# A change to a kernel

A Trainium2 kernel in Tile. Each change is traced through the code before it is run; then its result is given, and at the end why.

## The inputs

From the reference program:

~~~python
D_MODEL = 1024
BATCH = 1
SEQ = 512
DEPTH = 2
ATT_HEADS = 8
ATT_KV_GROUPS = 2
ATT_HPG = ATT_HEADS // ATT_KV_GROUPS
HEAD_DIM = 64
D_ATT = ATT_HEADS * HEAD_DIM
D_KV = ATT_KV_GROUPS * HEAD_DIM
N_BRANCH = 3
CMP_LEN = 32
CMP_STRIDE = 16
CMP_HIDDEN = 256
SLC_BLOCK = 64
SLC_TOPN = 16
WINDOW = 512
Q_BLOCK = 128
SEL_FORCE = 1.0e4
REL_BUCKETS = 32
REL_MAX_DIST = 128
GMLP_GROUPS = 4
GMLP_GROUP_DIM = 64
D_GMLP = GMLP_GROUPS * GMLP_GROUP_DIM
GMLP_CHUNK = 128
SSM_HEADS = 4
SSM_HEAD_DIM = 64
D_SSM = SSM_HEADS * SSM_HEAD_DIM
SSM_GROUPS = 2
SSM_STATE = 128
SSM_CONV = 4
SSM_CHUNK = 256
D_XBC = D_SSM + 2 * SSM_GROUPS * SSM_STATE
D_MIX = D_ATT + D_GMLP + D_SSM
D_ATT_IN = D_ATT + 6 * D_KV + ATT_HEADS * N_BRANCH
D_GMLP_IN = 2 * D_GMLP
D_SSM_IN = D_SSM + D_XBC + SSM_HEADS
D_IN = D_ATT_IN + D_GMLP_IN + D_SSM_IN
D_FF = 2816
N_SUB = 3
ALPHA = (2 * DEPTH) ** 0.25
BETA = (8 * DEPTH) ** -0.25
LN_EPS = 1e-5
kernel_name = "hybrid_nsa_gmlp_ssd_macaron_deepnorm"
~~~

The reference program's inputs, by name, type and shape:

~~~text
x: float32 [1, 512, 1024]
c: float32 [1, 1024]
rel_bias: float32 [32, 8]
ada_w: float32 [2, 1024, 9216]
ada_b: float32 [2, 9216]
ln_g: float32 [2, 3, 1024]
ln_b: float32 [2, 3, 1024]
ffn_w1: float32 [2, 2, 1024, 2816]
ffn_w3: float32 [2, 2, 1024, 2816]
ffn_w2: float32 [2, 2, 2816, 1024]
w_in: float32 [2, 1024, 2844]
w_out: float32 [2, 1024, 1024]
cmp_pe: float32 [2, 2, 32, 64]
cmp_w1: float32 [2, 2, 2048, 256]
cmp_b1: float32 [2, 2, 256]
cmp_w2: float32 [2, 2, 256, 64]
gmlp_ln_g: float32 [2, 256]
gmlp_ln_b: float32 [2, 256]
gmlp_ws: float32 [2, 4, 128, 128]
gmlp_bs: float32 [2, 4, 128]
ssm_conv_w: float32 [2, 4, 768]
ssm_conv_b: float32 [2, 768]
ssm_dt_bias: float32 [2, 4]
ssm_a_log: float32 [2, 4]
ssm_d: float32 [2, 4]
ssm_norm_g: float32 [2, 256]
~~~

## The kernel

This version passes the check below. Parts that the changes do not touch are left out, as marked.

~~~python
import math
from contextlib import ExitStack
import numpy as np
import concourse.bass as bass
import concourse.tile as tile
from concourse import mybir
from concourse._compat import with_exitstack
F32 = mybir.dt.float32
F32R = mybir.dt.float32r
AF = mybir.ActivationFunctionType
ALU = mybir.AluOpType
PSUM = bass.MemoryType.PSUM
DRAM = bass.MemoryType.DRAM
D = 1024
T = 512
DEPTH = 2
NF = 22
HF = 11
ALPHA = (2 * DEPTH) ** 0.25
EPS = 1e-5
NEG = -1.0e30
GC = 0.044715
GS = math.sqrt(2.0 / math.pi)
NTILE = 18
CA = 284
RES = 4
BLANE = 640
QORDER = (3, 2, 1, 0)
@with_exitstack
def kernel_body(ctx: ExitStack, tc: tile.TileContext, a: dict, out: bass.AP,
                             subs=((0, 0), (0, 1), (0, 2), (1, 0), (1, 1), (1, 2))):
    nc = tc.nc
    V, S, G, PE = nc.vector, nc.scalar, nc.gpsimd, nc.tensor
    const = ctx.enter_context(tc.tile_pool(name="const", bufs=1))
    wp = ctx.enter_context(tc.tile_pool(name="wp", bufs=5))
    bp = ctx.enter_context(tc.tile_pool(name="bp", bufs=8))
    sp = {k: ctx.enter_context(tc.tile_pool(name=f"sp_{k}", bufs=n))
          for k, n in (("s", 16), ("T", 5), ("P", 8), ("q", 3))}
    t4 = ctx.enter_context(tc.tile_pool(name="t4", bufs=4))
    t1 = ctx.enter_context(tc.tile_pool(name="t1", bufs=1))
    psp = {k: ctx.enter_context(tc.tile_pool(name=f"ps_{k}", bufs=n, space=PSUM))
           for k, n in (("A", 4), ("H", 2), ("O", 2))}
    dram = ctx.enter_context(tc.tile_pool(name="dram", bufs=1, space=DRAM))
    count = [0]
    def nm(s):
        count[0] += 1
        return f"{s}_{count[0]}"
    def slab(s, pool="s", dt=F32):
        return sp[pool].tile([128, 512], dt, tag=pool, name=nm(s))
    def big(s):
        return bp.tile([128, 1024], F32, tag="b", name=nm(s))
    def tiny(s, n, dt=F32):
        rot = s in ("mx", "sm", "fc", "st", "mv", "rs", "nr", "gst", "ss")
        return (t4 if rot else t1).tile([128, n], dt, tag=f"t_{s}", name=nm(s))
    def bank(k, s):
        return psp[k].tile([128, 512], F32, tag=k, name=nm(s))
    def load(dst, src):
        nc.sync.dma_start(dst, src)
    def bcast_row(src, n):
        return bass.AP(tensor=src.tensor, offset=src.offset, ap=[[0, 128], [1, n]])
    def raw_t(src, n=1024):
        raw = wp.tile([128, 1024], F32, tag="raw", name=nm("raw"), bufs=4)
        load(raw[:, :n], src)
        return raw
    def wsplit(src, n=1024, gain=None):
        raw = raw_t(src, n)
        if gain is not None:
            V.tensor_mul(raw, raw, gain)
        hi = wp.tile([128, 1024], F32R, tag="hi", name=nm("whi"))
        S.copy(hi[:, :n], raw[:, :n])
        lo = wp.tile([128, 1024], F32R, tag="lo", name=nm("wlo"))
        V.tensor_sub(lo[:, :n], raw[:, :n], hi[:, :n].bitcast(F32))
        return hi, lo
    def mm3(o, lh, ll, rh, rl, first, last):
        PE.matmul(o, lh, rh, start=first, stop=False)
        PE.matmul(o, lh, rl, start=False, stop=False)
        PE.matmul(o, ll, rh, start=False, stop=last)
    cst = const.tile([128, 512], F32, name="cst")
    load(cst, a["cst"])
    ident = cst[:, 0:128]
    tri = cst[:, 128:256]
    trio = cst[:, 128:512]
    ones = const.tile([128, 128], F32, name="ones")
    V.memset(ones, 1.0)
    ones_r = const.tile([128, 128], F32R, name="ones_r")
    V.tensor_copy(ones_r, ones)
    mhalf = const.tile([128, 8], F32, name="mhalf")
    V.memset(mhalf, -0.5)
    mrec = const.tile([128, 1], F32, name="mrec")
    V.memset(mrec, -1.0 / D)
    csil = const.tile([128, 8], F32, name="csil")
    x_sb = const.tile([128, 4, 1024], F32, name="x_sb")
    hT_hi = const.tile([128, 4, 8, 128], F32R, name="hT_hi")
    hT_lo = const.tile([128, 4, 8, 128], F32R, name="hT_lo")
# ... lines 95 to 97 left out
    S.activation(c_th, c_in, AF.Tanh, scale=0.5)
    V.scalar_tensor_tensor(c_th, c_th, 1.0, c_in, op0=ALU.add, op1=ALU.mult)
    V.tensor_scalar(csil, c_th, 0.5, None, op0=ALU.mult)
    def ada_acc(l, s, j):
        acc = big("acc")
        G.memset(acc, 0.0)
        col = (s * 3 + j) * D
        load(acc[0:1, :], a["ada_b"][l:l + 1, col:col + D])
        for k in range(8):
            raw = raw_t(a["ada_w"][l, k * 128:(k + 1) * 128, col:col + D])
            V.scalar_tensor_tensor(acc, raw, csil[:, k:k + 1], acc, op0=ALU.mult, op1=ALU.add)
            yield acc
    def ada_sum(acc, finish):
        hi = wp.tile([128, 1024], F32R, tag="hi", name=nm("ahi"))
        S.copy(hi, acc)
        lo = wp.tile([128, 1024], F32R, tag="lo", name=nm("alo"))
        V.tensor_sub(lo, acc, hi.bitcast(F32))
        for q in range(2):
            ps = bank("O", "adaps")
            sl = slice(q * 512, (q + 1) * 512)
            PE.matmul(ps, ones_r, hi[:, sl], start=True, stop=False)
            PE.matmul(ps, ones_r, lo[:, sl], start=False, stop=True)
            finish(sl, ps)
    mods = {}
    def ada_row(l, s, j):
        d = dram.tile([1, 1024], F32, tag=nm("mod"), name=nm("mod"))
        for acc in ada_acc(l, s, j):
            yield
        def keep(sl, ps):
            S.copy(acc[0:1, sl], ps[0:1, :])
        ada_sum(acc, keep)
        load(d, acc[0:1, :])
        mods[l, s, j] = d
    def mod_bcast(dst, key):
        load(dst, bcast_row(mods[key][0], 1024))
    def mod_cols(dst, key):
        src = mods[key]
        load(dst, bass.AP(tensor=src.tensor, offset=src.offset, ap=[[1, 128], [128, 8]]))
    def gate_par(l, s, P):
        g = P["G"] = big("G")
        mod_bcast(g, (l, s, 2))
        w = 1.0 if s == 1 else 0.25
        V.tensor_scalar(g, g, 1.0, w, op0=ALU.add, op1=ALU.mult)
    def norm_par(l, s, P):
        P["lg"], P["lb"] = big("lg"), big("lb")
        load(P["lg"], bcast_row(a["ln_g"][l, s], 1024))
        load(P["lb"], bcast_row(a["ln_b"][l, s], 1024))
    def next_par(l, s, nl, ns, P):
        GA = P["GA"] = big("GA")
        mod_bcast(GA, (nl, ns, 1))
        V.scalar_tensor_tensor(GA, GA, 1.0, P["lg"], op0=ALU.add, op1=ALU.mult)
        BB = P["BB"] = tiny("BB", 8)
        sc, sh = tiny("scc", 8), tiny("shc", 8)
        load(BB, a["lnb_c"][l, s])
        mod_cols(sc, (nl, ns, 1))
        mod_cols(sh, (nl, ns, 0))
        V.scalar_tensor_tensor(BB, sc, 1.0, BB, op0=ALU.add, op1=ALU.mult)
        V.tensor_add(BB, BB, sh)
    def turn(b, v, banks):
        tiles = []
        for q in range(2):
            ps = bank(banks[q], "hps")
            for i in range(4):
                k = 4 * q + i
                PE.transpose(ps[:, i * 128:(i + 1) * 128], v[:, k * 128:(k + 1) * 128], ident)
            tiles.append(ps)
        return tiles
    def spread(b, tiles, BB):
        for q in range(2):
            t = slab("hsum", "q")
            t3 = t.rearrange("p (k t) -> p k t", k=4)
            V.tensor_tensor(t3, tiles[q].rearrange("p (k t) -> p k t", k=4),
                            BB[:, 4 * q:4 * q + 4].unsqueeze(2).to_broadcast([128, 4, 128]), op=ALU.add)
            hh = hT_hi[:, b, 4 * q:4 * q + 4, :]
            S.copy(hh, t3)
            V.tensor_sub(hT_lo[:, b, 4 * q:4 * q + 4, :], t3, hh.bitcast(F32))
    def rsqrt(dst, src, scale, eps, n):
        V.tensor_scalar(dst, src, scale, eps, op0=ALU.mult, op1=ALU.add)
        G.tensor_tensor(dst, dst, mhalf[:, :n], op=ALU.pow)
    def residual(b, y, first, sums=None):
        for q in range(2):
            x = x_sb[:, b, q * 512:(q + 1) * 512]
            if first:
                V.scalar_tensor_tensor(x, x, ALPHA, y[q], op0=ALU.mult, op1=ALU.add)
            else:
                V.tensor_tensor_reduce(out=x, in0=y[q], in1=x, scale=1.0, scalar=0.0, op0=ALU.add, op1=ALU.add,
                                       accum_out=sums[:, q:q + 1])
    def post_norm(b, y, P, last, banks):
        x = x_sb[:, b, :]
        st = tiny("st", 4)
        residual(b, y, False, st)
        mv = tiny("mv", 4)
        V.scalar_tensor_tensor(mv[:, 0:1], st[:, 0:1], st[:, 1:2], mrec, op0=ALU.add, op1=ALU.mult)
        z = big("z")
        S.activation(z, x, AF.Square, bias=mv[:, 0:1], accum_out=mv[:, 1:2])
        rsqrt(mv[:, 2:3], mv[:, 1:2], 1.0 / D, EPS, 1)
        G.tensor_mul(mv[:, 3:4], mv[:, 0:1], mv[:, 2:3])
        S.activation(z, x, AF.Identity, bias=mv[:, 3:4], scale=mv[:, 2:3])
        if last:
            for q in range(2):
                sl = slice(q * 512, (q + 1) * 512)
                V.tensor_mul(x[:, sl], z[:, sl], P["lg"][:, sl])
                V.tensor_add(x[:, sl], x[:, sl], P["lb"][:, sl])
                load(out[b * 128:(b + 1) * 128, sl], x[:, sl])
            return
        v = big("v")
        V.tensor_mul(v, z, P["GA"])
        spread(b, turn(b, v, banks), P["BB"])
        V.tensor_mul(x, z, P["lg"])
        V.tensor_add(x, x, P["lb"])
    def hT(t, b0, b1, k):
        return t[:, b0:b1, k, :]
    def tok(ps, b0, b1):
        return ps.rearrange("p (b t) -> p b t", b=4)[:, b0:b1, :]
    def project(ps, w, b0=0, b1=4):
        hi, lo = w
        o = tok(ps, b0, b1)
        for k in range(8):
            sl = slice(k * 128, (k + 1) * 128)
            mm3(o, hi[:, sl], lo[:, sl], hT(hT_hi, b0, b1, k), hT(hT_lo, b0, b1, k), k == 0, k == 7)
    def ffn(l, s, P, last, bg, lead_order):
        e = s // 2
        homes = ["s"] * 16 + ["T"] * 5 + ["P"]
        def swiglu(f, h1, h3):
            th = slab("th", "q")
            S.activation(th, h1, AF.Tanh, scale=0.5)
            V.scalar_tensor_tensor(th, th, 1.0, h1, op0=ALU.add, op1=ALU.mult)
            V.tensor_mul(th, th, h3)
            i = 2 * (f % HF)
            hi, lo = slab("ghi", homes[i], F32R), slab("glo", homes[i + 1], F32R)
            S.copy(hi, th)
            V.tensor_sub(lo, th, hi.bitcast(F32))
            return hi, lo
        for half in range(2):
            fs = list(range(half * HF, (half + 1) * HF))
            g = {}
            todo = list(fs)
            if half == 0:
                lead = [todo.pop(0), todo.pop(0)]
                w = {f: (wsplit(a["w1"][l, e, f]), wsplit(a["w3"][l, e, f])) for f in lead}
                ps = {f: (bank("A", "h1"), bank("A", "h3")) for f in lead}
                for b0 in lead_order:
                    for f in lead:
                        for j in range(2):
                            project(ps[f][j], w[f][j], b0, b0 + 2)
                for f in lead:
                    g[f] = swiglu(f, *ps[f])
                    bg()
            for f in todo:
                w1, w3 = wsplit(a["w1"][l, e, f]), wsplit(a["w3"][l, e, f])
                h1, h3 = bank("A", "h1"), bank("A", "h3")
                project(h1, w1)
                project(h3, w3)
                g[f] = swiglu(f, h1, h3)
                bg()
            while "G" not in P:
                bg(True)
            homes_y = ["H", "A", "A", "O"]
            y = [[bank(homes_y[b], "y") for _ in range(2)] for b in range(4)]
            def down(f, w, b):
                ts = slice(b * 128, (b + 1) * 128)
                for q in range(2):
                    sl = slice(q * 512, (q + 1) * 512)
                    mm3(y[b][q], g[f][0][:, ts], g[f][1][:, ts], w[0][:, sl], w[1][:, sl],
                        f == fs[0], f == fs[-1])
            for f in fs[:-RES]:
                w = wsplit(a["w2"][l, e, f], gain=P["G"])
                for b in range(4):
                    down(f, w, b)
            ws = [wsplit(a["w2"][l, e, f], gain=P["G"]) for f in fs[-RES:]]
            for b in range(4):
                for f, w in zip(fs[-RES:], ws):
                    down(f, w, b)
                if half == 0:
                    residual(b, y[b], True)
                else:
                    post_norm(b, y[b], P, last, "HH")
    def make_bias():
        rb = tiny("rb", 8)
        load(rb[0:32, :], a["rel_bias"])
        V.memset(rb[32:33, :], NEG)
        oh = big("oh")
        load(oh[0:33, 0:BLANE], a["onehot"])
        row = big("row")
        for q, n in ((0, 512), (1, 128)):
            ps = bank("O", "rowps")
            PE.matmul(ps[0:8, :n], rb[0:33, :], oh[0:33, q * 512:q * 512 + n], start=True, stop=True)
            V.tensor_copy(row[0:8, q * 512:q * 512 + n], ps[0:8, :n])
        d = dram.tile([8, 128, BLANE], F32, name="lane")
        for h in range(8):
            yield
            load(d[h], row[h:h + 1, 0:BLANE].unsqueeze(1).to_broadcast([1, 128, BLANE]))
        lane.append(d)
    def gelu2(dst, src, n):
        t = slab("gl", "q")
        S.activation(t[:, :n], src, AF.Square)
        V.tensor_mul(t[:, :n], t[:, :n], src)
        V.scalar_tensor_tensor(t[:, :n], t[:, :n], GC, src, op0=ALU.mult, op1=ALU.add)
        S.activation(t[:, :n], t[:, :n], AF.Tanh, scale=GS)
        V.scalar_tensor_tensor(dst, t[:, :n], 1.0, src, op0=ALU.add, op1=ALU.mult)
    def mixer(l, P, last, lane, params):
# ... lines 299 to 313 left out
        G.affine_select(w3v, w3v, pattern=[[0, 4], [1, 128]], compare_op=ALU.is_ge, fill=0.0, base=0,
                        channel_multiplier=-1)
        wa = [wsplit(a["wA"][l, :, c * 852:c * 852 + n], n) for c, n in ((0, 852), (1, 852), (2, 568))]
        wb = [wsplit(a["wB"][l, :, c * 1024:(c + 1) * 1024]) for c in range(2)]
        dtx, gts = tiny("dtx", 16), tiny("gts", 96)
        vS, vW = slab("vS"), slab("vW")
        gv = [slab("gv"), slab("gv")]
        gmv = tiny("gmv", 8)
        for b in range(4):
            ta, tb = bank("A", "tA"), bank("A", "tB")
            for k in range(8):
                i, o = divmod(k, 3)
                sl = slice(o * CA, (o + 1) * CA)
                mm3(ta[:, :CA], hT_hi[:, b, k, :], hT_lo[:, b, k, :], wa[i][0][:, sl], wa[i][1][:, sl], k == 0, k == 7)
            for k in range(8):
                i, o = divmod(k, 4)
                sl = slice(o * 256, (o + 1) * 256)
                mm3(tb[:, :256], hT_hi[:, b, k, :], hT_lo[:, b, k, :], wb[i][0][:, sl], wb[i][1][:, sl], k == 0, k == 7)
            V.tensor_add(dtx[:, b * 4:b * 4 + 4], ta[:, 0:4], dtb)
            S.activation(gts[:, b * 24:(b + 1) * 24], ta[:, 4:28], AF.Tanh, scale=0.5)
# ... lines 334 to 340 left out
        V.tensor_scalar(gts, gts, 0.5, 0.5, op0=ALU.mult, op1=ALU.add)
        grs = tiny("grs", 4)
        rsqrt(grs, gmv.rearrange("p (b t) -> p t b", t=2)[:, 1, :], 1.0, 4 * EPS, 4)
        for b in range(4):
            dst = gv[b // 2][:, (b % 2) * 256:(b % 2 + 1) * 256]
            V.tensor_scalar(dst, dst, gmv[:, 2 * b:2 * b + 1], grs[:, b:b + 1], op0=ALU.subtract, op1=ALU.mult)
            V.tensor_mul(dst, dst, gln_g)
            V.tensor_add(dst, dst, gln_b)
        cw = tiny("cw", 30)
        V.tensor_scalar(cw, p2[:, 416:446], 0.5, None, op0=ALU.mult)
        def proj(i):
            w = wsplit(a["wS"][l, i])
            ps = bank("A", "pj")
            project(ps, w)
            return ps
        def conv(i, y):
            ps = proj(i)
            V.tensor_scalar(y, ps, cw[:, i * 4 + 3:i * 4 + 4], cw[:, 24 + i:25 + i], op0=ALU.mult, op1=ALU.add)
            for j in range(1, 4):
                V.scalar_tensor_tensor(y[:, j:], ps[:, :T - j], cw[:, i * 4 + 3 - j:i * 4 + 4 - j], y[:, j:],
                                       op0=ALU.mult, op1=ALU.add)
            th = slab("cth", "q")
            S.activation(th, y, AF.Tanh)
            V.scalar_tensor_tensor(y, th, 1.0, y, op0=ALU.add, op1=ALU.mult)
        blocks = []
        def compress_in(j):
            ps = proj(10 + j).rearrange("p (t e) -> p e t", e=2)
            Y = slab("Y", "P")
# ... lines 369 to 382 left out
        def pair(t):
            return [t[:, 0:512], t[:, 512:1024]]
# ... lines 385 to 418 left out
        S.activation(u, u, AF.Exp, scale=-1.0)
        V.tensor_scalar(r, u, 2.0, None, op0=ALU.add)
# ... lines 421 to 426 left out
        V.scalar_tensor_tensor(pl, pl, 1.0, u, op0=ALU.add, op1=ALU.mult)
        V.tensor_scalar(r, dtx, 0.0, None, op0=ALU.max)
        V.scalar_tensor_tensor(dt, pl, 2.0, r, op0=ALU.mult, op1=ALU.add)
# ... lines 430 to 441 left out
        for i in range(2):
            ps = bank("H", "xtp")
            for b in range(4):
                PE.transpose(ps[:, b * 128:(b + 1) * 128], xs[i][:, b * 128:(b + 1) * 128], ident)
            S.copy(Xt[i], ps)
        ps = bank("H", "btp")
        for g in range(2):
            for b in range(2):
                PE.transpose(ps[:, (2 * g + b) * 128:(2 * g + b + 1) * 128], Bm[g][:, b * 128:(b + 1) * 128], ident)
        Bt, St = pair(big("BtSt"))
        S.copy(Bt, ps)
        yp = [bank("O", "yp"), bank("O", "yp")]
        csL, wd = tiny("csL", 4), tiny("wd", 8)
        for c in range(2):
            for g in range(2):
                cb = bank("H", "cb")
                for j in range(2):
                    h = 2 * g + j
# ... lines 460 to 478 left out
                for j in range(2):
                    h = 2 * g + j
                    k0 = 2 * c * 4 + h
                    L = slab("L", "P")
# ... lines 483 to 538 left out
        Q = {}
        lo_half, hi_half = slice(0, 64), slice(64, 128)
        hid = None
        for i in range(4):
            ps = proj(12 + i)
            qa, qb_ = slab("qa", dt=F32R), slab("qb", dt=F32R)
            for t, r, o in ((qa, lo_half, hi_half), (qb_, hi_half, lo_half)):
                S.activation(t[r, :], ps[r, :], AF.Copy, scale=0.125)
                V.scalar_tensor_tensor(t[o, :], ps[r, :], 0.125, t[r, :].bitcast(F32),
                                       op0=ALU.mult, op1=ALU.subtract)
            Q[0, i], Q[1, i] = qa, qb_
            if hid is None:
                hid = bank("A", "hid")
            w = [raw_t(a["cw1"][l, j, :, i * 1024:(i + 1) * 1024]) for j in range(2)]
            for c in range(4):
                k = i * 4 + c
                for j in range(2):
                    PE.matmul(hid[j * 64:(j + 1) * 64, 0:256], blocks[j][:, k * 64:(k + 1) * 64],
                              w[j][:, c * 256:(c + 1) * 256], start=(k == 0), stop=(k == 15))
        K = {}
        for br in (1, 2):
            ps = proj(15 + br)
            kh = [slab("kh", dt=F32R), slab("kh", dt=F32R)]
            kl = slab("kl", dt=F32R)
            for g, r, o in ((0, lo_half, hi_half), (1, hi_half, lo_half)):
                S.copy(kh[g][r, :], ps[r, :])
                V.tensor_sub(kl[r, :], ps[r, :], kh[g][r, :].bitcast(F32))
                S.copy(kh[g][o, :], ps[r, :])
            K[br] = (kh, kl)
        hb, gl = slab("hb", "q"), slab("hg", "q")
        V.tensor_add(hb[:, 0:256], hid[:, 0:256], b1)
        gelu2(gl[:, 0:256], hb[:, 0:256], 256)
        ps = bank("A", "gtp")
        for q in range(2):
            PE.transpose(ps[:, q * 128:(q + 1) * 128], gl[:, q * 128:(q + 1) * 128], ident)
        gT = slab("gT", "q")
        S.activation(gT[:, 0:256], ps[:, 0:256], AF.Copy, scale=0.5)
        ps = bank("A", "kvc")
        for q in range(2):
            PE.matmul(ps[:, 0:64], w2k[:, q * 128:(q + 1) * 128], gT[:, q * 128:q * 128 + 64],
                      start=(q == 0), stop=(q == 1))
        for g in range(2):
            for q in range(2):
                PE.matmul(ps[0:31, 64 + g * 64:128 + g * 64], gT[:, q * 128 + 64 + g * 32:q * 128 + 95 + g * 32],
                          w2v[:, q * 64:(q + 1) * 64], start=(q == 0), stop=(q == 1))
        kch, kcl, vcm = tiny("kch", 64, F32R), tiny("kcl", 64, F32R), tiny("vcm", 128)
        S.copy(kch, ps[:, 0:64])
        V.tensor_sub(kcl, ps[:, 0:64], kch.bitcast(F32))
        S.copy(vcm[0:31, :], ps[0:31, 64:192])
        params()
        for k, o in zip((4, 5, 6, 7), og + g2):
            o3 = tok(o, 0, 4)
            hh = hT_hi[:, :, k, :]
            S.copy(hh, o3)
            V.tensor_sub(hT_lo[:, :, k, :], o3, hh.bitcast(F32))
        wo = {}
        def wout(tiles, b):
            y = []
            for q in range(2):
                y.append(bank("O", "y"))
                sl = slice(q * 512, (q + 1) * 512)
                for k in tiles:
                    w = wo[k]
                    mm3(y[q], hT_hi[:, b, k, :], hT_lo[:, b, k, :], w[0][:, sl], w[1][:, sl],
                        k == tiles[0], k == tiles[-1])
            return y
        lanes = {}
        def score(p, qb, br):
            nk = (qb + 1) * 128
            nv = 8 * qb + 7
            nn = nv if br == 0 else nk
            if p not in lanes:
                lanes[p] = []
                for g, i in heads(p):
                    t = slab("T", "T")
                    src = lane[0][g * 4 + i]
                    load(t, bass.AP(tensor=src.tensor, offset=src.offset + 127, ap=[[BLANE - 1, 128], [1, 512]]))
                    lanes[p].append(t)
            qs = slice(qb * 128, (qb + 1) * 128)
            mx, sm = tiny("mx", 4), tiny("sm", 4)
            pr = []
            for e, (g, i) in enumerate(heads(p)):
                r = (lo_half, hi_half)[g]
                if br == 0:
                    kh, kl = kch[:, g * 32:g * 32 + nv + 1], kcl[r, g * 32:g * 32 + nv + 1]
                else:
                    kh, kl = K[br][0][g][:, :nk], K[br][1][r, :nk]
                ps = bank("A", "S")
                o = ps[:, :nn + nn % 2]
                PE.matmul(o, Q[g, i][:, qs], kh, start=True, stop=False)
                PE.matmul(o, Q[g, i][r, qs], kl, start=False, stop=True)
                pt = slab("P", "P")
                c0 = 128 * (3 - qb)
                bias = lanes[p][e]
                bias = bias[:, c0 + 31:c0 + 31 + 16 * (nv - 1) + 1:16] if br == 0 else bias[:, c0:]
                m = mx[:, e:e + 1]
                V.tensor_tensor_reduce(out=pt[:, :nn], in0=ps[:, :nn], in1=bias, scale=-1.0, scalar=3.0e38,
                                       op0=ALU.add, op1=ALU.min, accum_out=m)
                if br == 0 and qb == 0:
                    V.scalar_tensor_tensor(m, m, 1.0e29, m, op0=ALU.is_lt, op1=ALU.mult)
                S.activation(pt[:, :nn], pt[:, :nn], AF.Exp, bias=m, scale=-1.0, accum_out=sm[:, e:e + 1])
                pr.append(pt)
            fc = tiny("fc", 4)
            V.tensor_scalar(fc, sm, 1e-30, None, op0=ALU.max)
            V.reciprocal(fc, fc)
            gv4 = gts[:, qb * 24:(qb + 1) * 24].rearrange("p (g i r) -> p r g i", g=2, i=4)[:, br, :, 2 * p:2 * p + 2]
            f4 = fc.rearrange("p (g i) -> p g i", g=2)
            V.tensor_tensor(f4, f4, gv4, op=ALU.mult)
            for e in range(4):
                if br == 2:
                    S.activation(pr[e][:, :nn], pr[e][:, :nn], AF.Copy, scale=fc[:, e:e + 1])
                else:
                    V.tensor_scalar(pr[e][:, :nn], pr[e][:, :nn], fc[:, e:e + 1], None, op0=ALU.mult)
            return pr
        def heads(p):
            return [(0, 2 * p), (0, 2 * p + 1), (1, 2 * p), (1, 2 * p + 1)]
        def gather(p, qb, br, pr, op):
            nv = 8 * qb + 7
            for kb in range(1 if br == 0 else qb + 1):
                n = nv if br == 0 else 128
                tp = bank("H", "tp")
                for e in range(4):
                    PE.transpose(tp[0:n, e * 128:(e + 1) * 128], pr[e][:, kb * 128:kb * 128 + n], ident)
                pt = slab("pt", "q")
                S.copy(pt[0:n, :], tp[0:n, :])
                for g, r in ((0, lo_half), (1, hi_half)):
                    if br == 0:
                        v = vcm[0:n, g * 64:(g + 1) * 64]
                    else:
                        v = (vS, vW)[br - 1][:, kb * 128 + g * 64:kb * 128 + (g + 1) * 64]
                    PE.matmul(op[r, 0:256], v, pt[0:n, g * 256:(g + 1) * 256], start=(br == 0),
                              stop=(br == 2 and kb == qb))
            if br == 2:
                o3 = op[:, 0:256].rearrange("p (i t) -> p i t", i=2)
                hh = hT_hi[:, qb, 2 * p:2 * p + 2, :]
                S.copy(hh, o3)
                V.tensor_sub(hT_lo[:, qb, 2 * p:2 * p + 2, :], o3, hh.bitcast(F32))
        units = [(p, qb, br) for p in range(2) for qb in QORDER for br in range(3)]
        later = {}
        for n, (p, qb, br) in enumerate(units):
            if br == 2:
                later.setdefault(n + 1, []).append((p, qb))
        cur = score(*units[0])
        op = None
        for n, (p, qb, br) in enumerate(units + [(2, 0, 0), (2, 0, 0)]):
            nxt = score(*units[n + 1]) if n + 1 < len(units) else None
            if n < len(units):
                if br == 0:
                    op = bank("O", "op")
                gather(p, qb, br, cur, op)
            cur = nxt
            for (pp, b) in later.get(n, []):
                if pp == 0:
                    if not wo:
                        for k in (4, 5, 6, 7):
                            wo[k] = wsplit(a["wo"][l, k], gain=P["G"])
                    residual(b, wout((4, 5, 6, 7), b), True)
                else:
                    if 0 not in wo:
                        for k in (0, 1, 2, 3):
                            wo[k] = wsplit(a["wo"][l, k], gain=P["G"])
                    post_norm(b, wout((0, 1, 2, 3), b), P, last, "OO")
    BB0 = tiny("BB", 8)
    GA0 = big("GA")
    def scale0(sl, ps):
        V.tensor_scalar(GA0[:, sl], ps, 1.0, None, op0=ALU.add)
    for acc in ada_acc(*subs[0], 1):
        pass
    ada_sum(acc, scale0)
    for b in range(4):
        load(x_sb[:, b, :], a["x"][b * 128:(b + 1) * 128, :])
    turned = []
    for b, banks in enumerate(("HH", "AA", "AA")):
        v = big("v")
        V.tensor_mul(v, x_sb[:, b, :], GA0)
        turned.append(turn(b, v, banks))
    for acc in ada_acc(*subs[0], 0):
        pass
    ps = bank("O", "shps")
    for k in range(8):
        PE.matmul(ps[:, k:k + 1], acc[:, k * 128:(k + 1) * 128], ones[:, 0:1], start=True, stop=True)
    V.tensor_copy(BB0, ps[:, 0:8])
    for b in range(3):
        spread(b, turned[b], BB0)
    v = big("v")
    V.tensor_mul(v, x_sb[:, 3, :], GA0)
    spread(3, turn(3, v, "HH"), BB0)
    lane = []
    order = []
    for n, (l, s) in enumerate(subs):
        order.append((l, s, 2))
        if n + 1 < len(subs):
            order += [(*subs[n + 1], 1), (*subs[n + 1], 0)]
    share = {0: 7, 2: 4, 3: 5}
    def need(*key):
        if key not in mods:
            for _ in ada_row(*key):
                pass
    def make_bg(n, P):
        l, s = subs[n]
        items = [k for k in order if k not in mods][:share.get(n, 0)]
        total = 9 * len(items) + (8 if n == 0 else 0)
        done = [0, 0]
        def parts():
            for key in items:
                yield from ada_row(*key)
                if key == (l, s, 2):
                    gate_par(l, s, P)
                if n + 1 < len(subs) and key == (*subs[n + 1], 0):
                    next_par(l, s, *subs[n + 1], P)
                yield
                if n == 0 and key == items[-3]:
                    yield from make_bias()
        gen = parts()
        def bg(more=False):
            done[0] += 0 if more else 1
            want = done[1] + 1 if more else min(total, done[0] * total // 20)
            while done[1] < want:
                done[1] += 1
                next(gen, None)
        return bg
    for n, (l, s) in enumerate(subs):
        last = n == len(subs) - 1
        P = {}
        def params():
            norm_par(l, s, P)
            if (l, s, 2) in mods:
                gate_par(l, s, P)
            if not last and (*subs[n + 1], 0) in mods:
                next_par(l, s, *subs[n + 1], P)
        if s == 1:
# ... lines 770 to 772 left out
            need(l, s, 2)
            if not last:
                need(*subs[n + 1], 1)
                need(*subs[n + 1], 0)
            mixer(l, P, last, lane, params)
        else:
            params()
            after_mixer = n > 0 and subs[n - 1][1] == 1
            ffn(l, s, P, last, make_bg(n, P), (2, 0) if after_mixer and QORDER[0] == 3 else (0, 2))
def _constants():
    ident = np.eye(128, dtype=np.float32)
    tri = np.triu(np.ones((128, 128), np.float32))
    cst = np.concatenate([ident, tri, np.ones((128, 128), np.float32), tri], axis=1)
    dist = 511 - np.arange(BLANE)
    n = np.maximum(dist, 0)
    large = 16 + np.floor(np.log(np.maximum(n, 1) / 16) / math.log(8) * 16 + 1e-9).astype(np.int64)
    bucket = np.where(n < 16, n, np.minimum(large, 31))
    bucket = np.where(dist < 0, 32, bucket)
    onehot = (np.arange(33)[:, None] == bucket[None, :]).astype(np.float32)
    return cst, onehot
def layout(i):
    L = DEPTH
    A = {}
# ... lines 796 to 802 left out
        A[k] = f[k]
# ... lines 804 to 808 left out
    q0, kc, vc, ks, vs, kw, vw, gt = 0, 512, 640, 768, 896, 1024, 1152, 1280
# ... lines 810 to 812 left out
    tiles = [sx + ar(t * 128, (t + 1) * 128) for t in range(6)]
# ... lines 814 to 819 left out
    ws = w[:, :, np.concatenate(tiles)].reshape(L, 8, 128, NTILE, 128)
# ... lines 821 to 827 left out
    def rep(v, n=128):
        return np.repeat(v[:, None], n, axis=1)
# ... lines 830 to 833 left out
    w2 = f["cmp_w2"].reshape(L, 2, 2, 128, 64)
    w2k = np.tile(w2[:, 0], (1, 1, 1, 2)).transpose(0, 2, 1, 3).reshape(L, 128, 256)
# ... lines 836 to 844 left out
def kernel(**inputs):
# ... lines 846 to 850 left out
    aps = {k[3:-5]: nc.dram_tensor(k, v.shape, mybir.dt.from_np(v.dtype), kind="ExternalInput").ap()
           for k, v in arrays.items()}
    out = nc.dram_tensor("out_0_dram", (T, D), F32, kind="ExternalOutput").ap()
# ... lines 854 to 858 left out
~~~

## The check

Each version is built for the chip and then run in the instruction-level simulator with its race detector on. The run must end, and the outputs must be finite and agree with the reference within bounds. A version can fail by a data race, a semaphore race, a deadlock, NaN or inf, wrong values, a read of memory that it has not written, or a refusal by the build. The simulator fills memory that was never written with NaN and refuses most reads of bytes that still belong to an earlier tile. Tile gives a tile its slot at its first write; tiles of one tag take their slots in the order in which the code first writes them, while other ready work may be reordered; a deadlock over slots is found when the kernel is built.

## Change 1, to the kernel above

~~~diff
--- before.py
+++ after.py
@@ -26,6 +26,9 @@
 RES = 4
 BLANE = 640
 QORDER = (3, 2, 1, 0)
+ACT_SCALE = ()
+AX = mybir.AxisListType
+LOOK = 1
 @with_exitstack
 def kernel_body(ctx: ExitStack, tc: tile.TileContext, a: dict, out: bass.AP,
                              subs=((0, 0), (0, 1), (0, 2), (1, 0), (1, 1), (1, 2))):
@@ -39,7 +42,7 @@
     t4 = ctx.enter_context(tc.tile_pool(name="t4", bufs=4))
     t1 = ctx.enter_context(tc.tile_pool(name="t1", bufs=1))
     psp = {k: ctx.enter_context(tc.tile_pool(name=f"ps_{k}", bufs=n, space=PSUM))
-           for k, n in (("A", 4), ("H", 2), ("O", 2))}
+           for k, n in (("S", 3), ("H", 2), ("P", 1), ("Y", 2))}
     dram = ctx.enter_context(tc.tile_pool(name="dram", bufs=1, space=DRAM))
     count = [0]
     def nm(s):
@@ -71,6 +74,16 @@
         lo = wp.tile([128, 1024], F32R, tag="lo", name=nm("wlo"))
         V.tensor_sub(lo[:, :n], raw[:, :n], hi[:, :n].bitcast(F32))
         return hi, lo
+    def wsplit_s(src, gain):
+        raw = raw_t(src)
+        V.tensor_mul(raw, raw, gain)
+        hi = [slab("wsh", dt=F32R) for _ in range(2)]
+        lo = [slab("wsl", dt=F32R) for _ in range(2)]
+        for q in range(2):
+            r = raw[:, q * 512:(q + 1) * 512]
+            S.copy(hi[q], r)
+            V.tensor_sub(lo[q], r, hi[q].bitcast(F32))
+        return hi + lo
     def mm3(o, lh, ll, rh, rl, first, last):
         PE.matmul(o, lh, rh, start=first, stop=False)
         PE.matmul(o, lh, rl, start=False, stop=False)
@@ -113,7 +126,7 @@
         lo = wp.tile([128, 1024], F32R, tag="lo", name=nm("alo"))
         V.tensor_sub(lo, acc, hi.bitcast(F32))
         for q in range(2):
-            ps = bank("O", "adaps")
+            ps = bank("Y", "adaps")
             sl = slice(q * 512, (q + 1) * 512)
             PE.matmul(ps, ones_r, hi[:, sl], start=True, stop=False)
             PE.matmul(ps, ones_r, lo[:, sl], start=False, stop=True)
@@ -166,8 +179,9 @@
         for q in range(2):
             t = slab("hsum", "q")
             t3 = t.rearrange("p (k t) -> p k t", k=4)
-            V.tensor_tensor(t3, tiles[q].rearrange("p (k t) -> p k t", k=4),
-                            BB[:, 4 * q:4 * q + 4].unsqueeze(2).to_broadcast([128, 4, 128]), op=ALU.add)
+            for i in range(4):
+                sl = slice(i * 128, (i + 1) * 128)
+                S.activation(t[:, sl], tiles[q][:, sl], AF.Identity, bias=BB[:, 4 * q + i:4 * q + i + 1])
             hh = hT_hi[:, b, 4 * q:4 * q + 4, :]
             S.copy(hh, t3)
             V.tensor_sub(hT_lo[:, b, 4 * q:4 * q + 4, :], t3, hh.bitcast(F32))
@@ -215,7 +229,7 @@
         for k in range(8):
             sl = slice(k * 128, (k + 1) * 128)
             mm3(o, hi[:, sl], lo[:, sl], hT(hT_hi, b0, b1, k), hT(hT_lo, b0, b1, k), k == 0, k == 7)
-    def ffn(l, s, P, last, bg, lead_order):
+    def ffn(l, s, P, last, bg, lead_order, params):
         e = s // 2
         homes = ["s"] * 16 + ["T"] * 5 + ["P"]
         def swiglu(f, h1, h3):
@@ -235,7 +249,7 @@
             if half == 0:
                 lead = [todo.pop(0), todo.pop(0)]
                 w = {f: (wsplit(a["w1"][l, e, f]), wsplit(a["w3"][l, e, f])) for f in lead}
-                ps = {f: (bank("A", "h1"), bank("A", "h3")) for f in lead}
+                ps = {f: (bank("S", "h1"), bank("H", "h3")) for f in lead}
                 for b0 in lead_order:
                     for f in lead:
                         for j in range(2):
@@ -243,35 +257,37 @@
                 for f in lead:
                     g[f] = swiglu(f, *ps[f])
                     bg()
+            if half == 0:
+                params()
             for f in todo:
                 w1, w3 = wsplit(a["w1"][l, e, f]), wsplit(a["w3"][l, e, f])
-                h1, h3 = bank("A", "h1"), bank("A", "h3")
+                h1, h3 = bank("S", "h1"), bank("H", "h3")
                 project(h1, w1)
                 project(h3, w3)
                 g[f] = swiglu(f, h1, h3)
                 bg()
             while "G" not in P:
                 bg(True)
-            homes_y = ["H", "A", "A", "O"]
-            y = [[bank(homes_y[b], "y") for _ in range(2)] for b in range(4)]
+            homes_y = ["YY", "HH", "SS", "SP"]
+            y = [[bank(homes_y[b][q], "y") for q in range(2)] for b in range(4)]
             def down(f, w, b):
                 ts = slice(b * 128, (b + 1) * 128)
                 for q in range(2):
                     sl = slice(q * 512, (q + 1) * 512)
-                    mm3(y[b][q], g[f][0][:, ts], g[f][1][:, ts], w[0][:, sl], w[1][:, sl],
-                        f == fs[0], f == fs[-1])
+                    wh, wl = (w[q], w[2 + q]) if len(w) == 4 else (w[0][:, sl], w[1][:, sl])
+                    mm3(y[b][q], g[f][0][:, ts], g[f][1][:, ts], wh, wl, f == fs[0], f == fs[-1])
             for f in fs[:-RES]:
                 w = wsplit(a["w2"][l, e, f], gain=P["G"])
                 for b in range(4):
                     down(f, w, b)
-            ws = [wsplit(a["w2"][l, e, f], gain=P["G"]) for f in fs[-RES:]]
+            ws = [(wsplit_s if half else wsplit)(a["w2"][l, e, f], gain=P["G"]) for f in fs[-RES:]]
             for b in range(4):
                 for f, w in zip(fs[-RES:], ws):
                     down(f, w, b)
                 if half == 0:
                     residual(b, y[b], True)
                 else:
-                    post_norm(b, y[b], P, last, "HH")
+                    post_norm(b, y[b], P, last, "YY")
     def make_bias():
         rb = tiny("rb", 8)
         load(rb[0:32, :], a["rel_bias"])
@@ -280,7 +296,7 @@
         load(oh[0:33, 0:BLANE], a["onehot"])
         row = big("row")
         for q, n in ((0, 512), (1, 128)):
-            ps = bank("O", "rowps")
+            ps = bank("Y", "rowps")
             PE.matmul(ps[0:8, :n], rb[0:33, :], oh[0:33, q * 512:q * 512 + n], start=True, stop=True)
             V.tensor_copy(row[0:8, q * 512:q * 512 + n], ps[0:8, :n])
         d = dram.tile([8, 128, BLANE], F32, name="lane")
@@ -320,7 +336,7 @@
         gv = [slab("gv"), slab("gv")]
         gmv = tiny("gmv", 8)
         for b in range(4):
-            ta, tb = bank("A", "tA"), bank("A", "tB")
+            ta, tb = bank("S", "tA"), bank("S", "tB")
             for k in range(8):
                 i, o = divmod(k, 3)
                 sl = slice(o * CA, (o + 1) * CA)
@@ -350,7 +366,7 @@
         V.tensor_scalar(cw, p2[:, 416:446], 0.5, None, op0=ALU.mult)
         def proj(i):
             w = wsplit(a["wS"][l, i])
-            ps = bank("A", "pj")
+            ps = bank("S", "pj")
             project(ps, w)
             return ps
         def conv(i, y):
@@ -450,7 +466,7 @@
                 PE.transpose(ps[:, (2 * g + b) * 128:(2 * g + b + 1) * 128], Bm[g][:, b * 128:(b + 1) * 128], ident)
         Bt, St = pair(big("BtSt"))
         S.copy(Bt, ps)
-        yp = [bank("O", "yp"), bank("O", "yp")]
+        yp = [bank("Y", "yp"), bank("Y", "yp")]
         csL, wd = tiny("csL", 4), tiny("wd", 8)
         for c in range(2):
             for g in range(2):
@@ -548,7 +564,7 @@
                                        op0=ALU.mult, op1=ALU.subtract)
             Q[0, i], Q[1, i] = qa, qb_
             if hid is None:
-                hid = bank("A", "hid")
+                hid = bank("P", "hid")
             w = [raw_t(a["cw1"][l, j, :, i * 1024:(i + 1) * 1024]) for j in range(2)]
             for c in range(4):
                 k = i * 4 + c
@@ -568,12 +584,12 @@
         hb, gl = slab("hb", "q"), slab("hg", "q")
         V.tensor_add(hb[:, 0:256], hid[:, 0:256], b1)
         gelu2(gl[:, 0:256], hb[:, 0:256], 256)
-        ps = bank("A", "gtp")
+        ps = bank("S", "gtp")
         for q in range(2):
             PE.transpose(ps[:, q * 128:(q + 1) * 128], gl[:, q * 128:(q + 1) * 128], ident)
         gT = slab("gT", "q")
         S.activation(gT[:, 0:256], ps[:, 0:256], AF.Copy, scale=0.5)
-        ps = bank("A", "kvc")
+        ps = bank("S", "kvc")
         for q in range(2):
             PE.matmul(ps[:, 0:64], w2k[:, q * 128:(q + 1) * 128], gT[:, q * 128:q * 128 + 64],
                       start=(q == 0), stop=(q == 1))
@@ -595,7 +611,7 @@
         def wout(tiles, b):
             y = []
             for q in range(2):
-                y.append(bank("O", "y"))
+                y.append(bank("Y", "y"))
                 sl = slice(q * 512, (q + 1) * 512)
                 for k in tiles:
                     w = wo[k]
@@ -603,52 +619,74 @@
                         k == tiles[0], k == tiles[-1])
             return y
         lanes = {}
+        Tc = tiny("Tc", 256)
+        def lane_load(p):
+            lanes[p] = []
+            for e, (g, i) in enumerate(heads(p)):
+                t = slab("T", "T")
+                src = lane[0][g * 4 + i]
+                load(t, bass.AP(tensor=src.tensor, offset=src.offset + 127, ap=[[BLANE - 1, 128], [1, 512]]))
+                S.copy(Tc[:, (4 * p + e) * 32:(4 * p + e + 1) * 32], t[:, 15:512:16])
+                lanes[p].append(t)
+        def factor(sm, p, qb, br):
+            V.tensor_scalar(sm, sm, 1e-30, None, op0=ALU.max)
+            V.reciprocal(sm, sm)
+            gv4 = gts[:, qb * 24:(qb + 1) * 24].rearrange("p (g i r) -> p r g i", g=2, i=4)[:, br, :, 2 * p:2 * p + 2]
+            f4 = sm.rearrange("p (g i) -> p g i", g=2)
+            V.tensor_tensor(f4, f4, gv4, op=ALU.mult)
+        def score_c(p, qb):
+            nv = 8 * qb + 7
+            qs = slice(qb * 128, (qb + 1) * 128)
+            ps = bank("S", "Sc")
+            for e, (g, i) in enumerate(heads(p)):
+                o = ps[:, e * 32:e * 32 + nv + 1]
+                ks = slice(g * 32, g * 32 + nv + 1)
+                PE.matmul(o, Q[g, i][:, qs], kch[:, ks], start=True, stop=False)
+                PE.matmul(o, Q[g, i][:, qs], kcl[:, ks], start=False, stop=True)
+            pt = slab("Pc", "P")
+            p4 = pt[:, 0:128].rearrange("p (e n) -> p e n", e=4)[:, :, 0:nv]
+            s4 = ps[:, 0:128].rearrange("p (e n) -> p e n", e=4)[:, :, 0:nv]
+            t4_ = Tc[:, p * 128:(p + 1) * 128].rearrange("p (e n) -> p e n", e=4)[:, :, 25 - 8 * qb:25 - 8 * qb + nv]
+            V.tensor_tensor(p4, s4, t4_, op=ALU.add)
+            mx, sm = tiny("mx", 4), tiny("sm", 4)
+            V.tensor_reduce(out=mx, in_=p4, op=ALU.max, axis=AX.X)
+            if qb == 0:
+                V.scalar_tensor_tensor(mx, mx, -1.0e29, mx, op0=ALU.is_gt, op1=ALU.mult)
+            V.tensor_tensor(p4, p4, mx.unsqueeze(2).to_broadcast([128, 4, nv]), op=ALU.subtract)
+            S.activation(p4, p4, AF.Exp)
+            V.tensor_reduce(out=sm, in_=p4, op=ALU.add, axis=AX.X)
+            factor(sm, p, qb, 0)
+            V.tensor_tensor(p4, p4, sm.unsqueeze(2).to_broadcast([128, 4, nv]), op=ALU.mult)
+            return [pt[:, e * 32:(e + 1) * 32] for e in range(4)]
         def score(p, qb, br):
+            if p not in lanes:
+                lane_load(p)
+            if br == 0:
+                return score_c(p, qb)
             nk = (qb + 1) * 128
-            nv = 8 * qb + 7
-            nn = nv if br == 0 else nk
-            if p not in lanes:
-                lanes[p] = []
-                for g, i in heads(p):
-                    t = slab("T", "T")
-                    src = lane[0][g * 4 + i]
-                    load(t, bass.AP(tensor=src.tensor, offset=src.offset + 127, ap=[[BLANE - 1, 128], [1, 512]]))
-                    lanes[p].append(t)
+            per = 2 if nk <= 256 else 1
             qs = slice(qb * 128, (qb + 1) * 128)
             mx, sm = tiny("mx", 4), tiny("sm", 4)
             pr = []
             for e, (g, i) in enumerate(heads(p)):
                 r = (lo_half, hi_half)[g]
-                if br == 0:
-                    kh, kl = kch[:, g * 32:g * 32 + nv + 1], kcl[r, g * 32:g * 32 + nv + 1]
+                if e % per == 0:
+                    ps, pt = bank("S", "S"), slab("P", "P")
+                cols = slice(e % per * nk, (e % per + 1) * nk)
+                o, w = ps[:, cols], pt[:, cols]
+                PE.matmul(o, Q[g, i][:, qs], K[br][0][g][:, :nk], start=True, stop=False)
+                PE.matmul(o, Q[g, i][r, qs], K[br][1][r, :nk], start=False, stop=True)
+                m = mx[:, e:e + 1]
+                V.tensor_tensor_reduce(out=w, in0=o, in1=lanes[p][e][:, 512 - nk:], scale=-1.0, scalar=3.0e38,
+                                       op0=ALU.add, op1=ALU.min, accum_out=m)
+                S.activation(w, w, AF.Exp, bias=m, scale=-1.0, accum_out=sm[:, e:e + 1])
+                pr.append(w)
+            factor(sm, p, qb, br)
+            for e in range(4):
+                if (br, e) in ACT_SCALE:
+                    S.activation(pr[e], pr[e], AF.Copy, scale=sm[:, e:e + 1])
                 else:
-                    kh, kl = K[br][0][g][:, :nk], K[br][1][r, :nk]
-                ps = bank("A", "S")
-                o = ps[:, :nn + nn % 2]
-                PE.matmul(o, Q[g, i][:, qs], kh, start=True, stop=False)
-                PE.matmul(o, Q[g, i][r, qs], kl, start=False, stop=True)
-                pt = slab("P", "P")
-                c0 = 128 * (3 - qb)
-                bias = lanes[p][e]
-                bias = bias[:, c0 + 31:c0 + 31 + 16 * (nv - 1) + 1:16] if br == 0 else bias[:, c0:]
-                m = mx[:, e:e + 1]
-                V.tensor_tensor_reduce(out=pt[:, :nn], in0=ps[:, :nn], in1=bias, scale=-1.0, scalar=3.0e38,
-                                       op0=ALU.add, op1=ALU.min, accum_out=m)
-                if br == 0 and qb == 0:
-                    V.scalar_tensor_tensor(m, m, 1.0e29, m, op0=ALU.is_lt, op1=ALU.mult)
-                S.activation(pt[:, :nn], pt[:, :nn], AF.Exp, bias=m, scale=-1.0, accum_out=sm[:, e:e + 1])
-                pr.append(pt)
-            fc = tiny("fc", 4)
-            V.tensor_scalar(fc, sm, 1e-30, None, op0=ALU.max)
-            V.reciprocal(fc, fc)
-            gv4 = gts[:, qb * 24:(qb + 1) * 24].rearrange("p (g i r) -> p r g i", g=2, i=4)[:, br, :, 2 * p:2 * p + 2]
-            f4 = fc.rearrange("p (g i) -> p g i", g=2)
-            V.tensor_tensor(f4, f4, gv4, op=ALU.mult)
-            for e in range(4):
-                if br == 2:
-                    S.activation(pr[e][:, :nn], pr[e][:, :nn], AF.Copy, scale=fc[:, e:e + 1])
-                else:
-                    V.tensor_scalar(pr[e][:, :nn], pr[e][:, :nn], fc[:, e:e + 1], None, op0=ALU.mult)
+                    V.tensor_scalar(pr[e], pr[e], sm[:, e:e + 1], None, op0=ALU.mult)
             return pr
         def heads(p):
             return [(0, 2 * p), (0, 2 * p + 1), (1, 2 * p), (1, 2 * p + 1)]
@@ -666,10 +704,10 @@
                         v = vcm[0:n, g * 64:(g + 1) * 64]
                     else:
                         v = (vS, vW)[br - 1][:, kb * 128 + g * 64:kb * 128 + (g + 1) * 64]
-                    PE.matmul(op[r, 0:256], v, pt[0:n, g * 256:(g + 1) * 256], start=(br == 0),
+                    PE.matmul(op[r, :], v, pt[0:n, g * 256:(g + 1) * 256], start=(br == 0),
                               stop=(br == 2 and kb == qb))
             if br == 2:
-                o3 = op[:, 0:256].rearrange("p (i t) -> p i t", i=2)
+                o3 = op.rearrange("p (i t) -> p i t", i=2)
                 hh = hT_hi[:, qb, 2 * p:2 * p + 2, :]
                 S.copy(hh, o3)
                 V.tensor_sub(hT_lo[:, qb, 2 * p:2 * p + 2, :], o3, hh.bitcast(F32))
@@ -678,15 +716,17 @@
         for n, (p, qb, br) in enumerate(units):
             if br == 2:
                 later.setdefault(n + 1, []).append((p, qb))
-        cur = score(*units[0])
+        probs = [score(*u) for u in units[:LOOK]]
         op = None
         for n, (p, qb, br) in enumerate(units + [(2, 0, 0), (2, 0, 0)]):
-            nxt = score(*units[n + 1]) if n + 1 < len(units) else None
+            if n + LOOK < len(units):
+                probs.append(score(*units[n + LOOK]))
             if n < len(units):
                 if br == 0:
-                    op = bank("O", "op")
-                gather(p, qb, br, cur, op)
-            cur = nxt
+                    if n % 6 == 0:
+                        opt = bank("P", "op")
+                    op = opt[:, (n % 6) // 3 * 256:(n % 6) // 3 * 256 + 256]
+                gather(p, qb, br, probs[n], op)
             for (pp, b) in later.get(n, []):
                 if pp == 0:
                     if not wo:
@@ -697,7 +737,7 @@
                     if 0 not in wo:
                         for k in (0, 1, 2, 3):
                             wo[k] = wsplit(a["wo"][l, k], gain=P["G"])
-                    post_norm(b, wout((0, 1, 2, 3), b), P, last, "OO")
+                    post_norm(b, wout((0, 1, 2, 3), b), P, last, "YY")
     BB0 = tiny("BB", 8)
     GA0 = big("GA")
     def scale0(sl, ps):
@@ -705,24 +745,17 @@
     for acc in ada_acc(*subs[0], 1):
         pass
     ada_sum(acc, scale0)
-    for b in range(4):
-        load(x_sb[:, b, :], a["x"][b * 128:(b + 1) * 128, :])
-    turned = []
-    for b, banks in enumerate(("HH", "AA", "AA")):
-        v = big("v")
-        V.tensor_mul(v, x_sb[:, b, :], GA0)
-        turned.append(turn(b, v, banks))
     for acc in ada_acc(*subs[0], 0):
         pass
-    ps = bank("O", "shps")
+    ps = bank("P", "shps")
     for k in range(8):
         PE.matmul(ps[:, k:k + 1], acc[:, k * 128:(k + 1) * 128], ones[:, 0:1], start=True, stop=True)
     V.tensor_copy(BB0, ps[:, 0:8])
-    for b in range(3):
-        spread(b, turned[b], BB0)
-    v = big("v")
-    V.tensor_mul(v, x_sb[:, 3, :], GA0)
-    spread(3, turn(3, v, "HH"), BB0)
+    for b in range(4):
+        load(x_sb[:, b, :], a["x"][b * 128:(b + 1) * 128, :])
+        v = big("v")
+        V.tensor_mul(v, x_sb[:, b, :], GA0)
+        spread(b, turn(b, v, ("YY", "HH", "SS", "YY")[b]), BB0)
     lane = []
     order = []
     for n, (l, s) in enumerate(subs):
@@ -776,9 +809,8 @@
                 need(*subs[n + 1], 0)
             mixer(l, P, last, lane, params)
         else:
-            params()
             after_mixer = n > 0 and subs[n - 1][1] == 1
-            ffn(l, s, P, last, make_bg(n, P), (2, 0) if after_mixer and QORDER[0] == 3 else (0, 2))
+            ffn(l, s, P, last, make_bg(n, P), (2, 0) if after_mixer and QORDER[0] == 3 else (0, 2), params)
 def _constants():
     ident = np.eye(128, dtype=np.float32)
     tri = np.triu(np.ones((128, 128), np.float32))
~~~

### Trace

**Step 1, the hunks in order.**
- Constants `ACT_SCALE = ()`, `AX` and `LOOK = 1`.
- PSUM tags A4/H2/O2 become S3/H2/P1/Y2.
- New `wsplit_s`, which takes four "s" slabs per weight.
- `adaps` moves to Y. `spread` adds BB with four ScalarE calls per bank.
- `ffn`: lead and loop banks are S/H, `params()` comes after the lead, y sits on YY/HH/SS/SP, `wsplit_s` serves the reserved weights of half 1, and turns use YY.
- `rowps`, `tA/tB`, `pj`, `yp`, `hid`, `gtp`, `kvc` and `wout` are retagged.
- New `Tc`, `lane_load`, `factor`, `score_c`. `score` packs two heads when nk <= 256. `fc` is gone.
- `gather` writes halves of one P bank. `probs` replaces cur/nxt.
- The prologue is reordered, and `params` is passed to `ffn`.

**Step 2, PSUM count.** 3+2+1+2 = 8 banks, the whole of PSUM. Left-out lines are outside the diff, so a `bank("A", ...)` there cannot be seen. In `ffn`, the lead takes 2 S and 2 H. y takes Y2, H2, then S2, then S+P: S 3, H 2, P 1, Y 2, exactly full. Does something written in between need a bank? `adaps` on Y is written only by `bg`, which precedes y in each half. `post_norm(0)` turns on YY after `residual` has read y[0], whose two Y banks are then free. No circular hold appears.

**Step 3, slots of tag "s" in half 1.** g occupies i = 0..15, that is f%11 = 0..7. The reserved weights belong to f%11 = 7..10, four times 4 = 16 slabs. After the loop over 0..6, 14 slots are free and g[7] holds two. ws for 7, 8, 9 take 12. For 10 the first writes go hi0, lo0 (slots 13, 14), then hi1 and lo1 need slots that g[7] and ws[7] hold.

Does the release of g[7] and ws[7] depend on them? Their last reader is `down(7, w, 3)`, written after `down(10, w, 0)`, which reads hi1 and lo1. In strict code order on PE this would be a cycle. The two, however, write different tiles, y[3] and y[0]. `down(7,3)` needs only y[3] after f = 6, g[7] and ws[7], all ready. Work that is ready may be reordered, while first writes within a tag keep code order, so (7..9, b=1..3) are scheduled while (10,0) is not ready. At run time PE holds that order, so no wait points backward. It closes on ready work passing blocked work, and it is the thinnest point.

**Step 4, is `P["lg"]` present when `next_par` reads it?** Two `bg()` calls precede `params()`. n=0: total 71, want = 2*71//20 = 7, and `gate_par` comes only at step 9 or 10. n=2: total 36, want 3. n=3: total 45, want 4; its first item is (1,1,0), whose `next_par` needs nine steps. n=5: total 0, and (1,2,2) is already in mods. In every case `params()` runs first. "b" tiles: lg, lb, G, GA, one acc, z, v make 7 of 8; the oh/row phase has lg, lb, G, GA, oh, row plus at most one acc. It holds.

**Step 5, `score_c` operands.** kch is a full 128-row copy of `ps[:, 0:64]` and kcl its full 128-row residual, and w2k is tiled twice, so both halves carry k. The second matmul now spans all rows: q_hi*kl plus q_lo*kl, a slightly fuller product. The columns g*32 .. g*32+nv+1 end at 64 at most (qb=3, nv=31). Outputs are 8, 16, 24 or 32 wide at e*32.

Each head's `start=True` clears the bits of the bank, but the previous head's group is complete, and its data stays. Matmuls complete in program order, and the two matmuls of a head are adjacent.

**Step 6, bias table.** `t[:, 15:512:16]` has 32 elements. The old start c0+31 = 128(3-qb)+31 corresponds to index (128(3-qb)+16)/16 = 25-8qb. qb=3: 1..32; qb=0: 25..32. Both end at 32. Tc columns (4p+e)*32 reach 256. The T slabs: p=1 needs four while five exist; p=0's last reads are in score(0,0,2), coded before score(1,3,0). Free.

**Step 7, the softmax.** Fully masked rows at qb=0: mx near -1e30, `is_gt -1e29` gives 0, so mx = 0; p - 0 = -1e30, exp gives 0, the sum is 0, clamped to 1e-30, its reciprocal 1e30 times gate times 0 is 0. Unmasked rows keep mx. For qb>=1 each row sees block 0. No inf arises. `s4` is the only PSUM input of its instruction, and outputs are fp32 in SBUF. Column nv of each head is not read.

**Step 8, packed `score`.** qb=1: nk=256, cols 0:256 and 256:512. qb=0: 0:128 and 128:256. qb=3: 512, one each. Bias start 512-nk equals 128(3-qb). PE writes head 1 in the bank that VectorE reads for head 0: both belong to one tile, and two engines on one bank of a tile are serialized by the dependency tracker. Head 1's bit clear comes after head 0's stop. P slabs peak at 4+4 = 8, equal to bufs. `factor` works in place on sm, and all reads of sm follow it.

**Step 9, the shared op bank.** n%6 = 0..2 uses columns 0:256; 3..5 uses 256:512. The `start` at n=3 clears the quadrants' bits over the bank, but the first half stopped at n=2, and its data remain for `S.copy` and `tensor_sub`. Within a unit group, g=0 and g=1 lie in different quadrants, and br 1, 2 accumulate on bits set by br 0. n=6 takes the one P slot again; the old tile's last reader is in gather n=5. `hid` (P) is read by `hb` before. `probs[n]` with LOOK=1 exists: at n=23 nothing is appended and 24 entries are there.

**Step 10, prologue and spread.** The shift acc is consumed by `shps` on P, then BB0 is written, then v, turn, spread for each b. Banks YY, HH, SS, YY: b=3 waits for b=0's spread. The bias column `4q+i` matches block i; ScalarE may read PSUM. x is loaded before the multiply.

**Step 11, SBUF.** const 52320 (49152+2048+1024+96), wp 57344, bp 32768, sp 65536: 207968 bytes. Of about 212,800, about 4,800 remain. Printed tinies: kch, kcl 512, vcm 512, gts 384, cw 128, dtx 64, and BB, scc, shc, rb, gmv, grs, csL, wd at 32 each, 256, give 1856. t4 with six tags of 4 x 32 was 768 and is now 640. Tc adds 1024. That makes 3520, leaving about 1,300 for tinies in left-out lines. The full total cannot be formed; net growth is 896 bytes. A residual risk.

**Step 12, weighing.** No fault is found. The riskiest new access is the write of ws[10]'s hi1/lo1 slabs, closed by `down(7, w, 3)` being ready on its own y[3] bank. Next come the SBUF total and unseen lines. The forecast is a pass, with deadlock or no space as the alternatives.

Verdict before the run: it passes the check (chance of passing: 77 in 100).

### Result

The version passed the check.

## Why change 1 passed

A near version failed with a data race:

~~~text
PsumBankConflict: PSUM bank conflict (core 0): PE WRITE(Sc_764_4508) and the earlier PE WRITE(Sc_764_4508) both use PSUM bank 2, partitions 0-31, and nothing orders them: the earlier instruction is PE instruction #2559 and engine PE is only synchronized with PE instructions through #2545. PSUM collision: two Tensor Engine matmuls from different row tiles (stationary operands at SBUF partitions 0 and 64, tiling mode 64x128) write the same PSUM bank quadrant (partitions 0-127 and 0-127) without ordering. The PE array runs different row tiles of one tiling mode concurrently; on trn2 this is NRT error 1004 (PSUM_COLLISION) at 4 or more fp32 columns per matmul and silently wrong sums at 1-2 colum [cut]
~~~

From that version to this one:

~~~diff
--- before.py
+++ after.py
@@ -640,9 +640,8 @@
             ps = bank("S", "Sc")
             for e, (g, i) in enumerate(heads(p)):
-                r = (lo_half, hi_half)[g]
                 o = ps[:, e * 32:e * 32 + nv + 1]
                 ks = slice(g * 32, g * 32 + nv + 1)
                 PE.matmul(o, Q[g, i][:, qs], kch[:, ks], start=True, stop=False)
-                PE.matmul(o, Q[g, i][r, qs], kcl[r, ks], start=False, stop=True)
+                PE.matmul(o, Q[g, i][:, qs], kcl[:, ks], start=False, stop=True)
             pt = slab("Pc", "P")
             p4 = pt[:, 0:128].rearrange("p (e n) -> p e n", e=4)[:, :, 0:nv]
@@ -666,5 +665,5 @@
                 return score_c(p, qb)
             nk = (qb + 1) * 128
-            per = max(1, 512 // nk) if nk != 384 else 1
+            per = 2 if nk <= 256 else 1
             qs = slice(qb * 128, (qb + 1) * 128)
             mx, sm = tiny("mx", 4), tiny("sm", 4)
~~~

Packing heads into one bank is where this could break. The Trainium skill's page on PSUM says different row tiles may not write one PSUM bank at the same time, and that software must keep them apart. `heads(p)` gives g = 0, 0, 1, 1, so a second matmul sliced by `r` starts at partition 0 for two heads and at 64 for the other two.

The near version wrote `kcl[r, ks]` for all four heads into one `Sc` bank. The message reports row tiles at partitions 0 and 64, mode 64x128, on `Sc_764_4508`; likely head 1's and head 2's second matmuls. Here `kcl[:, ks]` spans all rows, so `score_c` has no such row tiles. It is sound because `S.copy(kch, ps[:, 0:64])` and its residual fill both halves from the tiled `w2k`; the extra term is q_lo times k_lo.

`score` keeps `K[br][1][r, :nk]`, since `kl` holds a different group in each half. `per = 2 if nk <= 256 else 1` puts only heads 0,1 or heads 2,3 in a bank, so the second matmuls of a bank use one row tile. The near formula gave 512 // 128 = 4 at qb = 0, mixing both; its failure there is not run. In the kernel before the change each head had its own bank.

On a chip. No chip run of this version is shown, and a pass in the simulator leaves that open.

The trace in hindsight. The forecast was right, but no step met the real risk. Step 5 saw that the second matmul "now spans all rows" and took it as precision only, closing on "Matmuls complete in program order"; the near run shows the checker does not accept that order between row tiles. Step 8 paired PE with VectorE and never asked about PE against PE across g. The pass settles the slot doubt of step 3 and the space doubt of step 11, which rested partly on left-out lines.

To carry over. When several matmul outputs are packed into one PSUM bank, list the start partition of each operand slice and check that no bank quadrant receives writes from two different row tiles of one tiling mode without ordering.
